# A change to a kernel

A Trainium2 kernel in Tile. Each change is traced through the code before it is run; then its result is given, and at the end why.

## The inputs

From the reference program:

~~~python
D_MODEL = 1024
BATCH = 1
SEQ = 2048
DEPTH = 1
HEAD_DIM = 64
D_MIX = D_MODEL
RG_WIDTH = 3 * D_MIX // 8
HG_WIDTH = 3 * D_MIX // 8
SC_WIDTH = D_MIX - RG_WIDTH - HG_WIDTH
RG_HEADS = RG_WIDTH // HEAD_DIM
HG_HEADS = HG_WIDTH // HEAD_DIM
RG_CONV = 4
SC_CONV = 3
FFN_CONV = 3
RG_C = 8.0
HG_CHUNK = 64
D_FF = 2816
PLE_DIM = 256
EPS = 1e-6
PROJ_SIZES = [RG_WIDTH, RG_WIDTH,
              HG_WIDTH, HG_WIDTH, HG_WIDTH, HG_WIDTH,
              SC_WIDTH, SC_WIDTH, SC_WIDTH]
N_PROJ = sum(PROJ_SIZES)
PROJ_SPLITS = [int(s) for s in np.cumsum(PROJ_SIZES)[:-1]]
kernel_name = 'hymba_style_rglru_hgrn2_shortconv_hybrid'
_drawn_inputs = setup_inputs
def setup_inputs(seed: int = 0) -> dict:
    key = jax.random.key(seed)
    ks = jax.random.split(key, 24)
    n = jax.random.normal
    f32 = jnp.float32
    u = jax.random.uniform(ks[10], (DEPTH, RG_WIDTH), f32, 0.9, 0.999)
    a0 = u ** (1.0 / RG_C)
    rg_lambda = jnp.log(a0) - jnp.log1p(-a0)
    return {
        'x': n(ks[0], (BATCH, SEQ, D_MODEL), f32),
        'p': n(ks[1], (DEPTH, BATCH, SEQ, PLE_DIM), f32),
        'norm_mix_gain': 1.0 + 0.02 * n(ks[2], (DEPTH, D_MODEL), f32),
        'w_in': n(ks[3], (DEPTH, D_MODEL, N_PROJ), f32) * D_MODEL ** -0.5,
        'rg_conv_w': n(ks[4], (DEPTH, RG_CONV, RG_WIDTH), f32) * RG_CONV ** -0.5,
        'rg_conv_b': 0.01 * n(ks[5], (DEPTH, RG_WIDTH), f32),
        'rg_w_r': n(ks[6], (DEPTH, RG_HEADS, HEAD_DIM, HEAD_DIM), f32) * HEAD_DIM ** -0.5,
        'rg_b_r': 0.01 * n(ks[7], (DEPTH, RG_HEADS, HEAD_DIM), f32),
        'rg_w_i': n(ks[8], (DEPTH, RG_HEADS, HEAD_DIM, HEAD_DIM), f32) * HEAD_DIM ** -0.5,
        'rg_b_i': 0.01 * n(ks[9], (DEPTH, RG_HEADS, HEAD_DIM), f32),
        'rg_lambda': rg_lambda,
        'hg_lower_bounds': 0.1 * n(ks[11], (DEPTH, HG_WIDTH), f32),
        'sc_conv_w': n(ks[12], (DEPTH, SC_CONV, SC_WIDTH), f32) * SC_CONV ** -0.5,
        'mix_out_gain': 1.0 + 0.02 * n(ks[13], (DEPTH, D_MIX), f32),
        'w_out': n(ks[14], (DEPTH, D_MIX, D_MODEL), f32) * D_MIX ** -0.5,
        'norm_ffn_gain': 1.0 + 0.02 * n(ks[15], (DEPTH, D_MODEL), f32),
        'ffn_w_up': n(ks[16], (DEPTH, D_MODEL, 2 * D_FF), f32) * D_MODEL ** -0.5,
        'ffn_conv_w': n(ks[17], (DEPTH, FFN_CONV, 2 * D_FF), f32) * FFN_CONV ** -0.5,
        'ffn_w_down': n(ks[18], (DEPTH, D_FF, D_MODEL), f32) * D_FF ** -0.5,
        'ple_w_proj': n(ks[19], (DEPTH, PLE_DIM, D_MODEL), f32) * PLE_DIM ** -0.5,
        'ple_w_gate': n(ks[20], (DEPTH, D_MODEL, D_MODEL), f32) * D_MODEL ** -0.5,
        'final_norm_gain': 1.0 + 0.02 * n(ks[21], (D_MODEL,), f32),
    }
def setup_inputs(seed=0):
    import zlib
    import numpy as np
    out = dict(_drawn_inputs(seed))
    spreads = {}
    factors = {'rg_b_r': 23.712,
     'rg_b_i': 8.0,
     'mix_out_gain': 4.031,
     'norm_ffn_gain': 5.063,
     'final_norm_gain': 7.536}
    for name, (base, spread) in spreads.items():
        noise = np.random.default_rng([zlib.crc32(name.encode()), seed]).standard_normal(out[name].shape)
        drawn = base * np.exp(spread * noise) if base else spread * noise
        out[name] = __import__('jax').numpy.asarray(drawn.astype(out[name].dtype))
    for name, factor in factors.items():
        out[name] = (out[name] * factor).astype(out[name].dtype)
    return out
~~~

## The kernel

This version passes the check below.

~~~python
from contextlib import ExitStack
import numpy as np
import concourse.bass as bass
import concourse.tile as tile
from concourse import mybir
from concourse._compat import with_exitstack
F32 = mybir.dt.float32
F32R = mybir.dt.float32r
I32 = mybir.dt.int32
AF = mybir.ActivationFunctionType
ALU = mybir.AluOpType
AX = mybir.AxisListType
P = 128
SEQ = 2048
NH = 2
TH = SEQ // NH
CH = 512
NC = TH // CH
D = 1024
KD = D // P
DFF = 2816
NJ = DFF // P
PLE = 256
NP = PLE // P
EPS = 1e-6
C = 64
NL = 6
JG = 4
VCOLS = [("g1", 8), ("g2", 8), ("g3", 8), ("gm", 8), ("rcw", 12), ("rcb", 3), ("rbr", 3), ("rbi", 3),
         ("lam", 3), ("hlb", 3), ("scw", 6), ("fcw", 132)]
VOFF = {}
NV = 0
for _n, _w in VCOLS:
    VOFF[_n] = NV
    NV += _w
KIDENT, KONES, KBLK = 0, 128, 256
NK = 384
@with_exitstack
def trunk(ctx, tc, xT, pT, w_in, w_out, w_up, w_down, w_pp, w_pg, wr_bd, wi_bd, vecs, consts, masks, out):
    nc = tc.nc
    cp = ctx.enter_context(tc.tile_pool(name="cp", bufs=1))
    wp = ctx.enter_context(tc.tile_pool(name="wp", bufs=3))
    bp = ctx.enter_context(tc.tile_pool(name="bp", bufs=34))
    sp = ctx.enter_context(tc.tile_pool(name="sp", bufs=4))
    mm = ctx.enter_context(tc.tile_pool(name="mm", bufs=2, space=bass.MemoryType.PSUM))
    sm = ctx.enter_context(tc.tile_pool(name="sm", bufs=4, space=bass.MemoryType.PSUM))
    ACT = nc.scalar.activation
    TT = nc.vector.tensor_tensor
    TS = nc.vector.tensor_scalar
    STT = nc.vector.scalar_tensor_tensor
    MUL, ADD, SUB = ALU.mult, ALU.add, ALU.subtract
    MM = nc.tensor.matmul
    uid = [0]
    last_act = [None]
    def nm(s):
        uid[0] += 1
        return f"{s}_{uid[0]}"
    def t4(name="t4", dt=F32):
        return bp.tile([P, TH], dt, tag="b", name=nm(name))
    def split_chunk(src, name, eng=None):
        t = t4(name, F32R)
        split(t[:, :CH], t[:, CH:], src, eng)
        return t
    def t2(name="t2"):
        return sp.tile([P, CH], F32, tag="t2", name=nm(name))
    def ps2(name="ps2"):
        return mm.tile([P, TH], F32, tag="mm", name=nm(name))
    def ps1(n=CH, name="ps1"):
        return sm.tile([P, n], F32, tag="sm", name=nm(name))
    def cks(c):
        return slice(c * CH, (c + 1) * CH)
    wlist = []
    def ffn_order():
        ev = []
        groups = [list(range(j0, min(j0 + JG, NJ))) for j0 in range(0, NJ, JG)]
        for gi, js in enumerate(groups):
            for i, j in enumerate(js):
                ev.append(("up", j, None))
                if gi > 0 and i == (0 if gi < len(groups) - 1 else len(js) - 1):
                    ev.append(("down", gi - 1, groups[gi - 1]))
        ev.append(("down", len(groups) - 1, groups[-1]))
        return ev
    def kc(w):
        return w.rearrange("p k c -> p (k c)")
    IN_UNITS = [9, 6, 12, 15, 10, 7, 13, 16, 11, 8, 14, 17, 0, 3, 1, 4, 2, 5, 20, 22, 18, 21, 23, 19]
    for _ in range(NH):
        wlist += [kc(w_in[m]) for m in IN_UNITS]
        wlist += [kc(w_out[m]) for _ in range(NC) for m in range(KD)]
        for ev, i, js in ffn_order():
            if ev == "up":
                wlist += [kc(w_up[i]), kc(w_up[NJ + i])]
            else:
                per = KD // len(js)
                for m0 in range(0, KD, per):
                    wlist.append(w_down[m0 : m0 + per, :, js[0] : js[-1] + 1, :].rearrange("m p j c -> p m (j c)"))
        wlist += [kc(w_pg[m]) for _ in range(NC) for m in range(KD)]
    wq = []
    wpos = [0]
    def w_issue():
        if wpos[0] >= len(wlist):
            return
        src = wlist[wpos[0]]
        wpos[0] += 1
        w = wp.tile([P, 2, D], F32R, tag="w", name=nm("w"))
        raw = wp.tile([P, D], F32, tag="wr", name=nm("wr"), bufs=2)
        dst = raw
        if len(src.shape) == 3:
            dst = dst.rearrange("p (a b) -> p a b", b=src.shape[2])
        nc.sync.dma_start(dst, src)
        split(w[:, 0, :], w[:, 1, :], raw)
        wq.append(w)
    def w_next(ahead=2):
        while len(wq) <= ahead and wpos[0] < len(wlist):
            w_issue()
        return wq.pop(0)
    def split(hi, lo, src, eng=None):
        last_act[0] = ACT(hi, src, AF.Copy)
        (eng or nc.vector).tensor_tensor(lo, src, hi.bitcast(F32), op=SUB)
    def wsl(w, k):
        return w[:, 0, k * P : (k + 1) * P], w[:, 1, k * P : (k + 1) * P]
    def mm3(ps, wk, rk, start, stop):
        MM(ps, wk[0], rk[0], start=start, stop=False)
        MM(ps, wk[0], rk[1], start=False, stop=False)
        MM(ps, wk[1], rk[0], start=False, stop=stop)
    def hsl(t):
        return t[:, :CH], t[:, CH:]
    def proj_gen(ps, w, hs, order=None, k0=0, k1=KD):
        order = order or list(range(KD))
        for i in range(k0, k1):
            k = order[i]
            mm3(ps, wsl(w, k), hsl(hs[k]), i == 0, i == len(order) - 1)
            yield
    def run(g):
        for _ in g:
            pass
    kt = cp.tile([P, NK], F32, name="kt")
    ident = kt[:, KIDENT : KIDENT + P]
    onecol = kt[:, KONES : KONES + 1]
    blk = kt[:, KBLK : KBLK + P]
    vt = cp.tile([P, NV], F32, name="vt")
    def vec(name, i):
        o = VOFF[name] + i
        return vt[:, o : o + 1]
    epsc = cp.tile([P, 1], F32, name="epsc")
    class Norm:
        def __init__(self):
            self.sqs = []
        def add(self, src, last=False, big=False):
            sq = t4("sq")[:, :CH] if big else t2("sq")
            ACT(sq, src, AF.Square)
            if self.sqs and not last:
                TT(self.sqs[0], self.sqs[0], sq, op=ADD)
            else:
                self.sqs.append(sq)
        def rstd(self):
            pm = ps1(4, "pm")
            n = len(self.sqs)
            for t in range(4):
                for i, sq in enumerate(self.sqs):
                    MM(pm[:, t : t + 1], sq[:, t * P : (t + 1) * P], onecol, start=i == 0, stop=i == n - 1)
            v = sp.tile([P, 16], F32, tag="tiny", name=nm("v"), bufs=4)
            m, r, s, u = (v[:, 4 * i : 4 * i + 4] for i in range(4))
            TS(m, pm, 1.0 / D, EPS, op0=MUL, op1=ADD)
            ACT(s, m, AF.Sqrt)
            nc.vector.reciprocal(r, s)
            TT(u, r, r, op=MUL)
            TT(u, u, m, op=MUL)
            TS(u, u, -0.5, 1.5, op0=MUL, op1=ADD)
            TT(r, r, u, op=MUL)
            self.r = r
        def bcast(self):
            pr = ps1(name="pr")
            for t in range(4):
                MM(pr[:, t * P : (t + 1) * P], self.r[:, t : t + 1].to_broadcast([P, P]), ident, start=True, stop=True)
            return pr
    def head_norm(y, gain, scale=1.0):
        sq = t4("sqh")
        ACT(sq, y, AF.Square, scale=scale)
        yield
        for c in range(NC):
            pm = ps1(name="pmh")
            MM(pm, blk, sq[:, cks(c)], start=True, stop=True)
            ACT(sq[:, cks(c)], pm, AF.Ln, bias=epsc)
        ACT(sq, sq, AF.Exp, scale=-0.5)
        STT(y, y, gain, sq, op0=MUL, op1=MUL)
    ms = cp.tile([P, 64], F32, name="ms")
    nc.vector.memset(ms, 0.0)
    lam = vt[:, VOFF["lam"] : VOFF["lam"] + 3]
    c_neg, c_y, c_s, c_s2, c_p, nc8, pc8 = (ms[:, 3 * i : 3 * i + 3] for i in range(7))
    lbw, lbs, hlb, hom = (ms[:, 24 + 3 * i : 27 + 3 * i] for i in range(4))
    g8 = ms[:, 40:43]
    def derived():
        TS(c_neg, lam, -1.0, None, op0=MUL)
        TT(c_y, lam, c_neg, op=ALU.min)
        ACT(c_y, c_y, AF.Exp)
        hl = vt[:, VOFF["hlb"] : VOFF["hlb"] + 3]
        TT(lbw, hl, hl, op=SUB)
        ACT(lbw, lbw, AF.Exp)
        nc.vector.reciprocal(lbs, lbw)
        TT(lbw, lbw, lbs, op=MUL)
        TT(hlb, lbw, lbw, op=SUB)
        TS(hom, hlb, -1.0, 1.0, op0=MUL, op1=ADD)
        TS(c_s, c_y, 2.0, None, op0=ADD)
        nc.vector.reciprocal(c_s2, c_s)
        TT(c_s, c_y, c_s2, op=MUL)
        TT(c_s2, c_s, c_s, op=MUL)
        nc.vector.memset(c_p, 1.0 / 17)
        for i in (15, 13, 11, 9, 7, 5, 3, 1):
            TT(c_p, c_p, c_s2, op=MUL)
            TS(c_p, c_p, 1.0 / i, None, op0=ADD)
        TT(c_p, c_p, c_s, op=MUL)
        TS(c_neg, c_neg, 0.0, None, op0=ALU.max)
        STT(c_p, c_p, 2.0, c_neg, op0=MUL, op1=ADD)
        TS(pc8, c_p, 8.0, None, op0=MUL)
        TS(nc8, c_p, -8.0, None, op0=MUL)
        TS(g8, vt[:, VOFF["gm"] + 3 : VOFF["gm"] + 6], 0.125, None, op0=MUL)
    rgw = cp.tile([P, 2, 3, P], F32, name="rgw")
    mk = cp.tile([P, NL, C], I32, name="mk")
    utail = cp.tile([P, 3, 3], F32, name="utail")
    ctail = cp.tile([P, 2, 2], F32, name="ctail")
    ftail = cp.tile([P, 2 * NJ, 2], F32, name="ftail")
    hcar = cp.tile([P, 3], F32, name="hcar")
    scar = cp.tile([P, 3, C], F32, name="scar")
    def conv(dst, src, taps, bias, tail, first, last):
        n = len(taps)
        if bias is None:
            ACT(dst, src, AF.Copy, scale=taps[0])
        else:
            ACT(dst, src, AF.Identity, scale=taps[0], bias=bias)
        for d in range(1, n):
            STT(dst[:, d:TH], src[:, 0 : TH - d], taps[d], dst[:, d:TH], op0=MUL, op1=ADD)
            if not first:
                STT(dst[:, 0:d], tail[:, n - 1 - d : n - 1], taps[d], dst[:, 0:d], op0=MUL, op1=ADD)
        if not last:
            nc.vector.tensor_copy(tail, src[:, TH - n + 1 : TH])
    def h_apply(dst, xs, gain, pr, pool=()):
        for k in range(KD):
            s = t2("hx")
            STT(s, xs[k], vec(gain, k), pr, op0=MUL, op1=MUL)
            dst[k] = split_chunk(s, "h", nc.gpsimd if k in pool else None)
            yield
    def stats_stream(hf, c):
        n = Norm()
        for k in range(KD):
            s = t2("xs")
            nc.gpsimd.dma_start(s, xT[k, :, hf * TH + c * CH : hf * TH + (c + 1) * CH])
            n.add(s)
        n.rstd()
        return n
    def stats_stream(hf, c):
        n = Norm()
        for k in range(KD):
            s = t2("xs")
            nc.gpsimd.dma_start(s, xT[k, :, hf * TH + c * CH : hf * TH + (c + 1) * CH])
            n.add(s)
        n.rstd()
        return n
    nc.vector.memset(epsc, EPS)
    warm = cp.tile([P, 1], F32, name="warm")
    ACT(warm, epsc, AF.Sqrt)
    h = [[None] * KD for _ in range(NC)]
    x0 = [[], []]
    def x0_load(c):
        for k in range(0, KD, 2):
            t = t4("x0")
            nc.sync.dma_start(t.rearrange("p (k t) -> p k t", k=2), xT[k : k + 2, :, cks(c)].rearrange("k p t -> p k t"))
            x0[c] += [t[:, :CH], t[:, CH:]]
    x0_load(0)
    nc.sync.dma_start(kt, consts)
    w_issue()
    nc.sync.dma_start(vt, vecs)
    x0_load(1)
    w_issue()
    norms = [Norm(), Norm()]
    for k in range(KD):
        norms[0].add(x0[0][k])
    norms[0].rstd()
    for i, _ in enumerate(h_apply(h[0], x0[0], "g1", norms[0].bcast(), (1, 3, 5, 7))):
        norms[1].add(x0[1][i])
    norms[1].rstd()
    for i, _ in enumerate(h_apply(h[1], x0[1], "g1", norms[1].bcast(), (1, 3, 5, 7))):
        pass
    with tc.issue_after(last_act[0].ins):
        derived()
    nc.scalar.dma_start(mk, masks)
    nc.scalar.dma_start(rgw[:, 0], wr_bd)
    nc.scalar.dma_start(rgw[:, 1], wi_bd)
    nc.vector.memset(hcar, 0.0)
    nc.vector.memset(scar, 0.0)
    for hf in range(NH):
        first, last = hf == 0, hf == NH - 1
        T0 = hf * TH
        mx = tc.alloc_tile_pool(name=f"mx{hf}", bufs=1)
        accs, qzs = [], []
        for i in range(NC):
            t = mx.tile([P, 8, P], F32, name=nm("acc"))
            nc.gpsimd.memset(t, 0.0)
            accs.append(t)
        for i in range(2):
            t = mx.tile([P, 8, 2, C], F32, name=nm("qz"))
            nc.gpsimd.memset(t, 0.0)
            qzs.append(t)
        y = [None] * KD
        z = {}
        def hg_f(j, ps):
            f, K = t4("f"), t4("K")
            ACT(f, ps, AF.Sigmoid)
            TS(f, f, hom[:, j : j + 1], hlb[:, j : j + 1], op0=MUL, op1=ADD)
            TS(K, f, -1.0, 1.0, op0=MUL, op1=ADD)
            T = t4("T")
            tl = [f]
            o = 0
            for l in range(NL):
                n = TH >> (l + 1)
                src = tl[-1].rearrange("p (n two) -> p n two", two=2)
                dst = T[:, o : o + n]
                TT(dst, src[:, :, 0], src[:, :, 1], op=MUL)
                tl.append(dst)
                o += n
            z["K", j], z["T", j] = K, tl
        def hg_q(j, ps):
            Q, dv = t4("Q"), t4("dv")
            ACT(Q, ps, AF.Silu)
            TT(dv, Q, z["K", j], op=MUL)
            TT(Q, Q, z["T", j][0], op=MUL)
            z["Q", j], z["dv", j] = Q, dv
        def hg_v(j, ps):
            v = t4("v")
            ACT(v, ps, AF.Copy)
            z["v", j] = v
        def hg_g(j, ps):
            sg = t4("sg")
            ACT(sg, ps, AF.Silu)
            z["sg", j] = sg
        def rg_u(j, ps):
            u = t4("u")
            conv(u, ps, [vec("rcw", j * 4 + 3 - d) for d in range(4)], vec("rcb", j), utail[:, j, :], first, last)
            z["u", j] = u
        def rg_g(j, ps):
            g = t4("ge")
            ACT(g, ps, AF.Gelu_apprx_tanh)
            z["ge", j] = g
        def sc_c(j, ps):
            cc = t4("cc")
            ACT(cc, ps, AF.Copy)
            z["cc", j] = cc
        def sc_v(j, ps):
            cc, yt = z["cc", j], t4("ysc")
            TT(cc, cc, ps, op=MUL)
            conv(yt, cc, [vec("scw", j * 3 + 2 - d) for d in range(3)], None, ctail[:, j, :], first, last)
            z["y", j] = yt
        def sc_b(j, ps):
            TT(z["y", j], z["y", j], ps, op=MUL)
        EVAC = [(9, hg_f), (6, hg_q), (12, hg_v), (15, hg_g), (0, rg_u), (3, rg_g), (20, sc_c), (22, sc_v), (18, sc_b)]
        def evac(m, ps):
            for b0, fn in EVAC:
                if b0 <= m < b0 + (3 if b0 < 18 else 2):
                    fn(m - b0, ps)
        done = [0]
        def gemm():
            ws, pss = [w_next(), w_next()], [ps2("pz"), ps2("pz")]
            for c in range(NC):
                for i in range(2):
                    yield from proj_gen(pss[i][:, cks(c)], ws[i], h[c])
                    if c == NC - 1:
                        evac(IN_UNITS[i], pss[i])
                        done[0] += 1
            for m in IN_UNITS[2:]:
                w, ps = w_next(), ps2("pz")
                for c in range(NC):
                    yield from proj_gen(ps[:, cks(c)], w, h[c])
                evac(m, ps)
                done[0] += 1
        G = gemm()
        def fill(n):
            for _ in range(n):
                if next(G, 1) == 1:
                    return
        def fill_to(units):
            while done[0] < units and next(G, 1) is None:
                pass
        def weave(chain, units, steps):
            quanta = (units - done[0]) * NC * KD
            i = 0
            for _ in chain:
                i += 1
                fill(max(0, round(quanta * i / steps) - round(quanta * (i - 1) / steps)))
            fill_to(units)
        def hg_chain(j):
            K, Q, dv, v, tl = (z[n, j] for n in ("K", "Q", "dv", "v", "T"))
            for c in range(NC):
                pd = ps1(name="pd")
                MM(pd, blk, dv[:, cks(c)], start=True, stop=True)
                STT(dv[:, cks(c)], v[:, cks(c)], 64.0, pd, op0=MUL, op1=MUL)
            for l in range(NL):
                hb = 1 << l
                n = TH // (2 * hb)
                qz = qzs[l % 2]
                Kv = K.rearrange("p (n two h) -> p n two h", two=2, h=hb)
                Qv = Q.rearrange("p (n two h) -> p n two h", two=2, h=hb)
                Tv = tl[l].rearrange("p (n two) -> p n two", two=2)
                for hd in range(2):
                    rows = slice(hd * C, (hd + 1) * C)
                    ACT(qz[rows, :, hd, :].rearrange("p a (n h) -> p a n h", h=hb),
                        Q[rows, :].rearrange("p (a n two h) -> p a n two h", a=8, two=2, h=hb)[:, :, :, 1, :], AF.Copy)
                TT(Qv[:, :, 1, :], Qv[:, :, 1, :], Tv[:, :, 0:1].to_broadcast([P, n, hb]), op=MUL)
                yield
                pls = []
                for c in range(NC):
                    pl = ps1(name="pl")
                    for t in range(4):
                        tk = c * CH + t * P
                        MM(pl[:, t * P : (t + 1) * P], K[:, tk : tk + P], qz[:, c * 4 + t].rearrange("p a b -> p (a b)"),
                           start=True, stop=True)
                    pls.append(pl)
                TT(Kv[:, :, 0, :], Kv[:, :, 0, :], Tv[:, :, 1:2].to_broadcast([P, n, hb]), op=MUL)
                for c in range(NC):
                    av = accs[c].rearrange("p a (n two h) -> p a n two h", two=2, h=hb)[:, :, :, 1, :]
                    mv = mk[:, l, :].rearrange("p (n h) -> p n h", h=hb)[:, None, :, :].to_broadcast([P, 8, C // hb, hb])
                    nc.vector.copy_predicated(av, mv, pls[c].rearrange("p (a n h) -> p a n h", a=8, h=hb))
            yield
            prevS = scar[:, j, :]
            for c in range(NC):
                vT, kT = t2("vT"), t2("kT")
                for src, dst in ((v, vT), (K, kT)):
                    pt = ps1(name="pt")
                    for t in range(4):
                        tk = c * CH + t * P
                        nc.tensor.transpose(pt[:, t * P : (t + 1) * P], src[:, tk : tk + P], ident)
                    ACT(dst, pt, AF.Copy)
                yield
                pu = [ps1(4 * C, "pu"), ps1(4 * C, "pu")]
                for n in range(8):
                    t, rows = n // 2, slice((n % 2) * C, (n % 2) * C + C)
                    for hd in range(2):
                        cols = slice(t * P + hd * C, t * P + (hd + 1) * C)
                        MM(pu[n % 2][hd * C : (hd + 1) * C, t * C : (t + 1) * C], kT[rows, cols], vT[rows, cols],
                           start=True, stop=True)
                S = mx.tile([P, 8, C], F32, tag="S", name=nm("S"), bufs=2)
                Sin = []
                for n in range(8):
                    Sin.append(prevS)
                    STT(S[:, n, :], prevS, tl[NL][:, c * 8 + n : c * 8 + n + 1],
                        pu[n % 2][:, (n // 2) * C : (n // 2 + 1) * C], op0=MUL, op1=ADD)
                    prevS = S[:, n, :]
                pi = ps1(name="pi")
                for t in range(4):
                    for hd in range(2):
                        MM(pi[hd * C : (hd + 1) * C, t * P : (t + 1) * P], vT[:, t * P + hd * C : t * P + (hd + 1) * C],
                           accs[c][:, t * 2 + hd, :], start=True, stop=True)
                TT(dv[:, cks(c)], dv[:, cks(c)], pi, op=ADD)
                yield
                po = ps1(name="po")
                for n in range(8):
                    for hd in range(2):
                        rows = slice(hd * C, (hd + 1) * C)
                        MM(po[rows, n * C : (n + 1) * C], Sin[n][rows, :],
                           Q[rows, c * CH + n * C : c * CH + (n + 1) * C], start=True, stop=True)
                TT(dv[:, cks(c)], dv[:, cks(c)], po, op=ADD)
            if not last:
                nc.vector.tensor_copy(scar[:, j, :], prevS)
            yield from head_norm(dv, g8[:, j : j + 1], 0.125)
            TT(dv, dv, z["sg", j], op=MUL)
            y[3 + j] = dv
        def rg_chain(j):
            u = z["u", j]
            gates = [t4("r"), t4("ig")]
            for c in range(NC):
                for gi, bname in ((0, "rbr"), (1, "rbi")):
                    pg = ps1(name="pg")
                    MM(pg, rgw[:, gi, j, :], u[:, cks(c)], start=True, stop=True)
                    ACT(gates[gi][:, cks(c)], pg, AF.Sigmoid, bias=vec(bname, j))
            r, ig = gates
            a = t4("a")
            ACT(a, r, AF.Exp, scale=nc8[:, j : j + 1])
            ACT(r, r, AF.Tanh, scale=pc8[:, j : j + 1])
            TT(u, u, ig, op=MUL)
            yield
            ACT(ig, a, AF.Square)
            STT(r, ig, 1.0, r, op0=ADD, op1=MUL)
            ACT(r, r, AF.Sqrt)
            TT(u, u, r, op=MUL)
            nc.vector.tensor_tensor_scan(u, a, u, 0.0 if first else hcar[:, j : j + 1], op0=MUL, op1=ADD)
            if not last:
                nc.vector.tensor_copy(hcar[:, j : j + 1], u[:, TH - 1 : TH])
            TT(u, u, z["ge", j], op=MUL)
            yield
            yield from head_norm(u, vec("gm", j))
            y[j] = u
        def sc_chain(j):
            yield
            yield from head_norm(z["y", j], vec("gm", 6 + j))
            y[6 + j] = z["y", j]
        fill_to(4)
        weave(hg_chain(0), 8, 12)
        weave(hg_chain(1), 12, 12)
        weave(hg_chain(2), 16, 12)
        weave(rg_chain(0), 18, 3)
        weave(rg_chain(1), 20, 3)
        weave(rg_chain(2), 22, 3)
        weave(sc_chain(0), 24, 2)
        mx.release()
        order = [3, 4, 5, 0, 1, 2, 6, 7]
        ys = [[None] * KD for _ in range(NC)]
        def ysplit(k):
            for c in range(NC):
                ys[c][k] = split_chunk(y[k][:, cks(c)], "ys")
        for k in order[:-1]:
            ysplit(k)
        x = [None] * KD
        h = [[None] * KD for _ in range(NC)]
        def out_evac(c, m, ps, n):
            xr = t2("xr")
            nc.gpsimd.dma_start(xr, xT[m, :, T0 + c * CH : T0 + (c + 1) * CH])
            if c == 0:
                x[m] = t4("x")
            TT(x[m][:, cks(c)], xr, ps, op=ADD)
            n.add(x[m][:, cks(c)], m == KD - 1)
        def h2_apply(c, pr, pool=()):
            return h_apply(h[c], [x[k][:, cks(c)] for k in range(KD)], "g2", pr, pool)
        norms = [Norm(), Norm()]
        happ = iter(())
        for c in range(NC):
            for m0 in range(0, KD, 2):
                ps = ps2("po2")
                pr2 = [ps[:, cks(0)], ps[:, cks(1)]]
                if c == 0 and m0 == 0:
                    chain = sc_chain(1)
                    next(chain)
                    ws = [w_next(), w_next()]
                    g = [proj_gen(pr2[i], ws[i], [ys[c][k] or y[3] for k in range(KD)], order, 0, KD - 1) for i in range(2)]
                    next(chain)
                    run(g[0])
                    run(chain)
                    ysplit(7)
                    run(g[1])
                    for i in range(2):
                        run(proj_gen(pr2[i], ws[i], ys[c], order, KD - 1, KD))
                        out_evac(c, m0 + i, pr2[i], norms[c])
                else:
                    for i in range(2):
                        g = proj_gen(pr2[i], w_next(), ys[c], order)
                        for q, _ in enumerate(g):
                            if q % 4 == 1:
                                next(happ, None)
                        out_evac(c, m0 + i, pr2[i], norms[c])
                        if c == 1 and m0 == 0:
                            if i == 0:
                                norms[0].rstd()
                            else:
                                happ = h2_apply(0, norms[0].bcast())
        run(happ)
        ff = tc.alloc_tile_pool(name=f"ff{hf}", bufs=5)
        acts = {}
        def up(j, head=False):
            ms_ = (j, NJ + j)
            ws, pss = [None] * 2, [None] * 2
            gu = [None] * 2
            def cv(i):
                m = ms_[i]
                t = t4("gu") if i == 0 else ff.tile([P, TH], F32, tag="ff", name=nm("u"))
                conv(t, pss[i], [vec("fcw", m * 3 + 2 - d) for d in range(3)], None, ftail[:, m, :], first, last)
                gu[i] = t
            if head:
                for i in range(2):
                    ws[i], pss[i] = w_next(), ps2("pu2")
                run(proj_gen(pss[0][:, cks(0)], ws[0], h[0]))
                norms[1].rstd()
                run(proj_gen(pss[1][:, cks(0)], ws[1], h[0], None, 0, 4))
                run(h2_apply(1, norms[1].bcast(), (1, 3, 5, 7)))
                run(proj_gen(pss[1][:, cks(0)], ws[1], h[0], None, 4, 8))
                for i in range(2):
                    run(proj_gen(pss[i][:, cks(1)], ws[i], h[1]))
                    cv(i)
            else:
                for i in range(2):
                    ws[i], pss[i] = w_next(), ps2("pu2")
                    for c in range(NC):
                        run(proj_gen(pss[i][:, cks(c)], ws[i], h[c]))
                    cv(i)
            g, u = gu
            ACT(g, g, AF.Silu)
            TT(g, g, u, op=MUL)
            hi, lo = t4("ahi", F32R), t4("alo", F32R)
            split(hi, lo, g)
            acts[j] = (hi, lo)
        xs = [[None] * KD for _ in range(NC)]
        def xsplit(c, k):
            xs[c][k] = split_chunk(x[k][:, cks(c)], "xs")
        def down_one(js, w, mi, m, c):
            n = len(js)
            ps = ps1(name="pdn")
            for i, j in enumerate(js):
                mm3(ps, wsl(w, mi * n + i), [a[:, cks(c)] for a in acts[j]], i == 0, i == n - 1)
            TT(x[m][:, cks(c)], x[m][:, cks(c)], ps, op=ADD)
        def down(js, end):
            per = KD // len(js)
            if not end:
                for m0 in range(0, KD, per):
                    w = w_next()
                    for mi in range(per):
                        for c in range(NC):
                            down_one(js, w, mi, m0 + mi, c)
            else:
                ws = [w_next() for _ in range(KD // per)]
                for c in range(NC):
                    for m in range(KD):
                        down_one(js, ws[m // per], m % per, m, c)
                        xsplit(c, m)
        evs = ffn_order()
        for i, (ev, k, js) in enumerate(evs):
            if ev == "up":
                up(k, i == 0)
            else:
                down(js, i == len(evs) - 1)
            if i == len(evs) // 2 and not last:
                nstats = [stats_stream(hf + 1, c) for c in range(NC)]
        ff.release()
        pl = tc.alloc_tile_pool(name=f"pl{hf}", bufs=1)
        pws = []
        for i in range(2):
            raw = wp.tile([P, D], F32, tag="wr", name=nm("wr"), bufs=2)
            hi, lo = (pl.tile([P, D], F32R, name=nm("pw")) for _ in range(2))
            nc.sync.dma_start(raw.rearrange("p (m a) -> p m a", m=4), w_pp[4 * i : 4 * i + 4].rearrange("m p k c -> p m (k c)"))
            split(hi, lo, raw)
            pws.append((hi, lo))
        def finish(c, n):
            pr = n.bcast()
            for m in range(KD):
                s = t4("o")[:, :CH] if last and c == 1 else pl.tile([P, CH], F32, tag="o", name=nm("o"), bufs=2)
                STT(s, x[m][:, cks(c)], vec("g3", m), pr, op0=MUL, op1=MUL)
                nc.sync.dma_start(out[m, :, T0 + c * CH : T0 + (c + 1) * CH], s)
                yield
        fnorm = [Norm(), Norm()]
        hn = [[None] * KD for _ in range(NC)]
        todo = iter(())
        for c in range(NC):
            raw, phi, plo = t4("pr"), t4("ph", F32R), t4("pl", F32R)
            nc.sync.dma_start(raw.rearrange("p (k t) -> p k t", k=NP), pT[:, :, T0 + c * CH : T0 + (c + 1) * CH].rearrange("k p t -> p k t"))
            split(phi, plo, raw)
            if c == 1 and not last:
                xn = []
                for k in range(KD):
                    t = t4("xn")
                    nc.gpsimd.dma_start(t, xT[k, :, T0 + TH : T0 + 2 * TH])
                    xn.append(t)
                h0 = h_apply(hn[0], [t[:, cks(0)] for t in xn], "g1", nstats[0].bcast(), (1, 3, 5, 7))
            for m in range(KD):
                pp = ps1(name="pp")
                for k in range(NP):
                    wk = [a[:, ((m % 4) * NP + k) * P : ((m % 4) * NP + k + 1) * P] for a in pws[m // 4]]
                    mm3(pp, wk, (phi[:, cks(k)], plo[:, cks(k)]), k == 0, k == NP - 1)
                ps = ps2("pgt")[:, :CH]
                for q, _ in enumerate(proj_gen(ps, w_next(), xs[c])):
                    if q % 4 == 1:
                        next(todo, None)
                g = t2("g")
                ACT(g, ps, AF.Sigmoid)
                TT(g, g, pp, op=MUL)
                TT(x[m][:, cks(c)], x[m][:, cks(c)], g, op=ADD)
                fnorm[c].add(x[m][:, cks(c)], m == KD - 1)
                if c == 1 and m == 0:
                    fnorm[0].rstd()
                if c == 1 and m == 1:
                    todo = zip(finish(0, fnorm[0]), h0 if not last else range(99))
        run(todo)
        if not last:
            run(h_apply(hn[1], [t[:, cks(1)] for t in xn], "g1", nstats[1].bcast(), (1, 3, 5, 7)))
        fnorm[1].rstd()
        run(finish(1, fnorm[1]))
        pl.release()
        h = hn
def _tiles(w, nk):
    k, m = w.shape
    return np.ascontiguousarray(w.reshape(nk, P, m // P, P).transpose(2, 1, 0, 3))
def _cols(v):
    return v.reshape(-1, P).T
def _consts():
    k = np.zeros((P, NK), np.float32)
    k[:, KIDENT : KIDENT + P] = np.eye(P)
    k[:, KONES : KONES + P] = 1.0
    for i in range(2):
        k[i * 64 : i * 64 + 64, KBLK + i * 64 : KBLK + i * 64 + 64] = 1.0 / 64
    s = np.arange(P)[:, None]
    mk = np.zeros((P, NL, C), np.int32)
    for l in range(NL):
        hb = 1 << l
        i = np.arange(C)[None, :]
        t = (i // hb) * 2 * hb + hb + i % hb
        mk[:, l, :] = (s // (2 * hb) == t // (2 * hb)) & (s % (2 * hb) < hb)
    return k, mk
def kernel(**inputs):
    import concourse.bacc as _bacc
    from concourse.bass_utils import run_bass_kernel_spmd as _run
    a = {k: np.asarray(v) for k, v in inputs.items()}
    def blockdiag(w):
        o = np.zeros((P, 3, P), np.float32)
        for i in range(6):
            r = (i % 2) * 64
            o[r : r + 64, i // 2, r : r + 64] = w[0, i]
        return o
    def taps(w):
        n, c = w.shape
        return w.reshape(n, c // P, P).transpose(2, 1, 0).reshape(P, -1)
    parts = {
        "g1": _cols(a["norm_mix_gain"][0]), "g2": _cols(a["norm_ffn_gain"][0]), "g3": _cols(a["final_norm_gain"]),
        "gm": _cols(a["mix_out_gain"][0]), "rcw": taps(a["rg_conv_w"][0]), "rcb": _cols(a["rg_conv_b"][0]),
        "rbr": _cols(a["rg_b_r"][0].reshape(-1)), "rbi": _cols(a["rg_b_i"][0].reshape(-1)),
        "lam": _cols(a["rg_lambda"][0]), "hlb": _cols(a["hg_lower_bounds"][0]), "scw": taps(a["sc_conv_w"][0]),
        "fcw": taps(a["ffn_conv_w"][0]),
    }
    consts, masks = _consts()
    arrs = [
        ("xT", np.ascontiguousarray(a["x"][0].T).reshape(KD, P, SEQ)),
        ("pT", np.ascontiguousarray(a["p"][0, 0].T).reshape(NP, P, SEQ)),
        ("w_in", _tiles(a["w_in"][0], KD)),
        ("w_out", _tiles(a["w_out"][0], KD)),
        ("w_up", _tiles(a["ffn_w_up"][0], KD)),
        ("w_down", _tiles(a["ffn_w_down"][0], NJ)),
        ("w_pp", _tiles(a["ple_w_proj"][0], NP)),
        ("w_pg", _tiles(a["ple_w_gate"][0], KD)),
        ("wr_bd", blockdiag(a["rg_w_r"])),
        ("wi_bd", blockdiag(a["rg_w_i"])),
        ("vecs", np.ascontiguousarray(np.concatenate([parts[n] for n, _ in VCOLS], 1))),
        ("consts", consts),
        ("masks", masks),
    ]
    nc = _bacc.Bacc("TRN2", target_bir_lowering=False, num_devices=1)
    arrays, args = {}, []
    for n, v in arrs:
        arrays["in_" + n] = v
        args.append(nc.dram_tensor("in_" + n, v.shape, mybir.dt.from_np(v.dtype), kind="ExternalInput").ap())
    args.append(nc.dram_tensor("out_y", (KD, P, SEQ), F32, kind="ExternalOutput").ap())
    with tile.TileContext(nc) as tc:
        trunk(tc, *args)
    r = _run(nc, [arrays], core_ids=[0])
    o = r.results[0]["out_y"]
    return np.ascontiguousarray(o.reshape(D, SEQ).T).reshape(1, SEQ, D)
~~~

## The check

Each version is built for the chip and then run in the instruction-level simulator with its race detector on. The run must end, and the outputs must be finite and agree with the reference within bounds. A version can fail by a data race, a semaphore race, a deadlock, NaN or inf, wrong values, a read of memory that it has not written, or a refusal by the build. The simulator fills memory that was never written with NaN and refuses most reads of bytes that still belong to an earlier tile. Tile gives a tile its slot at its first write; tiles of one tag take their slots in the order in which the code first writes them, while other ready work may be reordered; a deadlock over slots is found when the kernel is built. The race detector takes semaphore waits and drains, with what follows from them, as order. Queue order serves between TensorE's matmuls and transposes, except in the row-tile case below; on another engine it does not order a compute instruction's write after an earlier compute instruction's read, whatever the distance. It also counts as data races, when nothing orders them, two engines on one PSUM bank and 32-partition quadrant, reads included; two matmuls from different row tiles of one tiling mode into one bank and quadrant; and two Pool instructions in which different Q7 cores both read or both write the same 16 partitions, the cores being counted from each operand's start partition. A wait on an engine's compute instruction covers its earlier compute instructions. Most reads of SBUF or PSUM bytes last written under another tensor's name are refused, padding included.

## Change 1, to the kernel above

~~~diff
--- before.py
+++ after.py
@@ -25,7 +25,7 @@
 EPS = 1e-6
 C = 64
 NL = 6
-JG = 4
+JG = 3
 VCOLS = [("g1", 8), ("g2", 8), ("g3", 8), ("gm", 8), ("rcw", 12), ("rcb", 3), ("rbr", 3), ("rbi", 3),
          ("lam", 3), ("hlb", 3), ("scw", 6), ("fcw", 132)]
 VOFF = {}
@@ -39,8 +39,8 @@
 def trunk(ctx, tc, xT, pT, w_in, w_out, w_up, w_down, w_pp, w_pg, wr_bd, wi_bd, vecs, consts, masks, out):
     nc = tc.nc
     cp = ctx.enter_context(tc.tile_pool(name="cp", bufs=1))
-    wp = ctx.enter_context(tc.tile_pool(name="wp", bufs=3))
-    bp = ctx.enter_context(tc.tile_pool(name="bp", bufs=34))
+    wp = ctx.enter_context(tc.tile_pool(name="wp", bufs=4))
+    bp = ctx.enter_context(tc.tile_pool(name="bp", bufs=32))
     sp = ctx.enter_context(tc.tile_pool(name="sp", bufs=4))
     mm = ctx.enter_context(tc.tile_pool(name="mm", bufs=2, space=bass.MemoryType.PSUM))
     sm = ctx.enter_context(tc.tile_pool(name="sm", bufs=4, space=bass.MemoryType.PSUM))
@@ -80,6 +80,8 @@
                     ev.append(("down", gi - 1, groups[gi - 1]))
         ev.append(("down", len(groups) - 1, groups[-1]))
         return ev
+    def down_per(js):
+        return {1: 8, 2: 4, 3: 2, 4: 2}[len(js)]
     def kc(w):
         return w.rearrange("p k c -> p (k c)")
     IN_UNITS = [9, 6, 12, 15, 10, 7, 13, 16, 11, 8, 14, 17, 0, 3, 1, 4, 2, 5, 20, 22, 18, 21, 23, 19]
@@ -90,7 +92,7 @@
             if ev == "up":
                 wlist += [kc(w_up[i]), kc(w_up[NJ + i])]
             else:
-                per = KD // len(js)
+                per = down_per(js)
                 for m0 in range(0, KD, per):
                     wlist.append(w_down[m0 : m0 + per, :, js[0] : js[-1] + 1, :].rearrange("m p j c -> p m (j c)"))
         wlist += [kc(w_pg[m]) for _ in range(NC) for m in range(KD)]
@@ -103,11 +105,12 @@
         wpos[0] += 1
         w = wp.tile([P, 2, D], F32R, tag="w", name=nm("w"))
         raw = wp.tile([P, D], F32, tag="wr", name=nm("wr"), bufs=2)
-        dst = raw
+        dst, n = raw, D
         if len(src.shape) == 3:
-            dst = dst.rearrange("p (a b) -> p a b", b=src.shape[2])
+            n = src.shape[1] * src.shape[2]
+            dst = dst[:, :n].rearrange("p (a b) -> p a b", b=src.shape[2])
         nc.sync.dma_start(dst, src)
-        split(w[:, 0, :], w[:, 1, :], raw)
+        split(w[:, 0, :n], w[:, 1, :n], raw[:, :n])
         wq.append(w)
     def w_next(ahead=2):
         while len(wq) <= ahead and wpos[0] < len(wlist):
@@ -260,16 +263,17 @@
     ACT(warm, epsc, AF.Sqrt)
     h = [[None] * KD for _ in range(NC)]
     x0 = [[], []]
-    def x0_load(c):
+    def x_load(xs, hf, c, eng):
+        t0 = hf * TH + c * CH
         for k in range(0, KD, 2):
-            t = t4("x0")
-            nc.sync.dma_start(t.rearrange("p (k t) -> p k t", k=2), xT[k : k + 2, :, cks(c)].rearrange("k p t -> p k t"))
-            x0[c] += [t[:, :CH], t[:, CH:]]
-    x0_load(0)
+            t = t4("xl")
+            eng.dma_start(t.rearrange("p (k t) -> p k t", k=2), xT[k : k + 2, :, t0 : t0 + CH].rearrange("k p t -> p k t"))
+            xs += [t[:, :CH], t[:, CH:]]
+    x_load(x0[0], 0, 0, nc.sync)
     nc.sync.dma_start(kt, consts)
     w_issue()
     nc.sync.dma_start(vt, vecs)
-    x0_load(1)
+    x_load(x0[1], 0, 1, nc.sync)
     w_issue()
     norms = [Norm(), Norm()]
     for k in range(KD):
@@ -558,7 +562,7 @@
             gu = [None] * 2
             def cv(i):
                 m = ms_[i]
-                t = t4("gu") if i == 0 else ff.tile([P, TH], F32, tag="ff", name=nm("u"))
+                t = ff.tile([P, TH], F32, tag="ff", name=nm("gu"))
                 conv(t, pss[i], [vec("fcw", m * 3 + 2 - d) for d in range(3)], None, ftail[:, m, :], first, last)
                 gu[i] = t
             if head:
@@ -594,7 +598,7 @@
                 mm3(ps, wsl(w, mi * n + i), [a[:, cks(c)] for a in acts[j]], i == 0, i == n - 1)
             TT(x[m][:, cks(c)], x[m][:, cks(c)], ps, op=ADD)
         def down(js, end):
-            per = KD // len(js)
+            per = down_per(js)
             if not end:
                 for m0 in range(0, KD, per):
                     w = w_next()
@@ -639,12 +643,10 @@
             nc.sync.dma_start(raw.rearrange("p (k t) -> p k t", k=NP), pT[:, :, T0 + c * CH : T0 + (c + 1) * CH].rearrange("k p t -> p k t"))
             split(phi, plo, raw)
             if c == 1 and not last:
-                xn = []
-                for k in range(KD):
-                    t = t4("xn")
-                    nc.gpsimd.dma_start(t, xT[k, :, T0 + TH : T0 + 2 * TH])
-                    xn.append(t)
-                h0 = h_apply(hn[0], [t[:, cks(0)] for t in xn], "g1", nstats[0].bcast(), (1, 3, 5, 7))
+                xn = [[], []]
+                for i in range(NC):
+                    x_load(xn[i], hf + 1, i, nc.gpsimd)
+                h0 = h_apply(hn[0], xn[0], "g1", nstats[0].bcast(), (1, 3, 5, 7))
             for m in range(KD):
                 pp = ps1(name="pp")
                 for k in range(NP):
@@ -665,7 +667,7 @@
                     todo = zip(finish(0, fnorm[0]), h0 if not last else range(99))
         run(todo)
         if not last:
-            run(h_apply(hn[1], [t[:, cks(1)] for t in xn], "g1", nstats[1].bcast(), (1, 3, 5, 7)))
+            run(h_apply(hn[1], xn[1], "g1", nstats[1].bcast(), (1, 3, 5, 7)))
         fnorm[1].rstd()
         run(finish(1, fnorm[1]))
         pl.release()
~~~

### Trace

1. Hunks in order.
 - `JG` 4→3: FFN groups, event list, `wlist`.
 - `wp` bufs 3→4 (tag "w"); `bp` bufs 34→32 (tag "b", 4 KiB each).
 - New `down_per`, used in `wlist` and in `down`.
 - `w_issue`: partial units of `n` columns.
 - `x0_load` becomes `x_load(xs, hf, c, eng)`: two k-blocks per tile.
 - `cv`: both conv outputs now in tag "ff" (5 slots).
 - `xn`: two lists filled by `x_load` on gpsimd, read by both `h_apply` calls.

2. Space. Tag "w" is `[P, 2, D]` at 4 bytes, 8192 bytes per partition. The fourth buffer adds 8192; two fewer `[P, TH]` tiles remove 2·4096 = 8192. Tag "wr" stays at two 4096-byte slots and the "ff" pool at 5. The SBUF total is unchanged to the byte, and PSUM pools are untouched.

3. Groups. NJ = 22 with JG = 3 gives seven groups of 3 and one of [21]: 22 up + 8 down = 30 events. For gi = 1 (j = 3): up(3), down(0), up(4), up(5). For gi = 7, `len(js) - 1` = 0: up(21), down(6), then down(7). `wlist` and the execution both use `ffn_order()` and `down_per`, so units are popped in the order issued.

4. Unit shapes. Three js: per = 2, four units, source `[P, 2, 384]`, n = 768, and `dst[:, :768]` is rearranged with b = 384, a = 2. Readers use `wsl(w, mi * n + i)`, at most 1·3+2 = 5, columns 640..767. Does anything read beyond 768, where this tile was never written? No; the split also stops at `[:n]`. One js: per = 8, source `[P, 8, 128]`, n = 1024, index mi·1+0 up to 7. For two-dimensional sources n = D. In `(j c)` the slice over j is contiguous with full c, so the merge is valid.

5. End down. `ws = [w_next() for _ in range(KD // per)]` takes one unit; `ws[m // 8]` is `ws[0]`, and `m % 8` = m. Its accumulation has one `mm3`: start on its first matmul, stop on its third. Every (c, m) is visited, so x receives all 22 contributions once.

6. Weight slots. `w_next` keeps two queued after a pop, and at most two units are held by consumers, four live in all. Four slots cover this. The raw tile for `pws` follows queued "wr" tiles, whose splits need only "w" slots freed by the downs; no path leads back to `pws`.

7. Does tag "b" with 32 slots suffice in the FFN? Live: x 8, h 16 = 24. Acts 0..2 take 6; `ahi`/`alo` of up(3) take 2, giving 32. `g` no longer occupies one, since `cv` writes it in "ff". up(4) comes after down(0), whose matmuls free 6. down(0) needs only "sm", "w" and x, so it can run while a later `ahi` waits for a slot. No cycle.

8. End of the FFN: h (16) is last read by up(21). `xsplit` adds up to 16 `xs`: 8 + 16 + acts[21] 2 = 26, with group 6's six tiles making 32 at worst; down(6) frees them without needing any `xs`.

9. "ff" slots: two per up (g, u), released after `TT(g, g, u)` and `split(hi, lo, g)`. Five slots hold two js plus one. If up(4)'s `ahi` waits, it waits on down(0), which reads no "ff" tile.

10. Mixer peak against 32. h 16. Head 0: f, K, T, Q, dv, v, sg = 7. During `weave(hg_chain(0), 8, 12)` head 1 adds 7: 30, and `sqh` makes 31 even with f uncounted as freed. During chain 1: 16 + y 1 + 7 + 7 = 31, but f of head 1 is last read at level l = 0 (`tl[l]`), so it is free well before `sqh`, which brings the count back to 31. Chain 2: 16 + 2 + 7 + 4 (u, ge twice) + 1 = 30. rg 0: 16 + 3 + 6 + 3 + 1 = 29. rg 1: 16 + 4 + 4 + 3 + cc and ysc 2 + 1 = 30. rg 2 and sc 0 are lower. All fit.

11. Output projection. `ys` 16 plus x 8 = 24, with y tiles leaving as they are split. For c = 1, ys[0] is dead, so ys[1] 8 + x 8 + h[0] 8 = 24; adding h[1] after ys[1] frees also gives 24.

12. PLE phase, hf = 0. At c = 1: x 8, xs[1] 8, phi/plo 2, xn 8 = 26. `todo` then writes 8 hn[0] before xs[1] is done (two steps per m from m = 2). Is 26 + 8 = 34 over 32, with held `hx` tiles able to block "t2" order? The new layout answers it: xn[0] has four tiles of two k each, and each is dead after its second `h_apply` step. The count ends at 26 + 8 − 4 = 30 and never passes 31. Before that, the xn loads may wait for xs[0], which c = 0 matmuls free without them. hn[1] afterwards: x 8 + xn[1] 4 + hn 8 + 8 = 28.

13. Next half: x 8 + hn 16 = 24 while z tiles start; `finish(1, ...)` frees x using "o" and "sm" only, so later waits end.

14. `x_load` data. `t0 = hf * TH + c * CH`; with hf + 1 = 1 this gives 1024 and 1536, the columns of the old halves. Two blocks per tile go to `[:, :CH]` and `[:, CH:]`, so `xs[k]` is block k for k = 0..7. `xs +=` extends the passed list in place, before its reads. The inner `i` shadows nothing read later. gpsimd may issue this plain same-dtype DMA; the Trainium skill's DMA page restricts only transposes to the hardware-generated path. In the last half `xn` is neither made nor read.

15. `stats_stream` now fires at i = 15 rather than 14; it uses only "t2", "tiny" and "sm". "tiny" takes nstats twice plus fnorm twice: at most 4 slots, which it has.

16. Weighing: no unordered access is added, since all new tiles are pool tiles with tracked dependencies. The riskiest place is tag "b" at exactly 32 in up(3), closed by `t = ff.tile([P, TH], F32, tag="ff", ...)` taking `g` out; next is hn[0] against xn, closed by the paired tiles. Regrouping changes only fp32 summation order. The forecast is a pass.

Verdict before the run: it passes the check (chance of passing: 90 in 100).

### Result

The version passed the check.

## Why change 1 passed

A near version deadlocked:

~~~text
DeadlockException: Deadlock detected!
Tile alo_490_3858 (needed by I-3860, InstTensorTensor from kernel.py::118) is waiting for a slot of tag 'b' of pool 'bp' (bufs=32); all of that tag's slots are held by ahi_459_3485, ahi_469_3609, ahi_479_3733, ahi_489_3857, alo_460_3486, alo_470_3610, alo_480_3734, gu_484_3791, h_393_3062, h_395_3079, h_401_3107, h_403_3124, h_410_3153, h_412_3170, h_418_3198, h_420_3215, h_442_3375, h_444_3380, h_446_3385, h_448_3390, h_450_3395, h_452_3400, h_454_3405, h_456_3410, x_339_2724, x_342_2733, x_348_2770, x_353_2806, x_359_2843, x_364_2879, x_370_2916, x_375_2952.
[cut]
~~~

From that version to this one:

~~~diff
--- before.py
+++ after.py
@@ -26,5 +26,5 @@
 C = 64
 NL = 6
-JG = 4
+JG = 3
 VCOLS = [("g1", 8), ("g2", 8), ("g3", 8), ("gm", 8), ("rcw", 12), ("rcb", 3), ("rbr", 3), ("rbi", 3),
          ("lam", 3), ("hlb", 3), ("scw", 6), ("fcw", 132)]
@@ -81,4 +81,6 @@
         ev.append(("down", len(groups) - 1, groups[-1]))
         return ev
+    def down_per(js):
+        return {1: 8, 2: 4, 3: 2, 4: 2}[len(js)]
     def kc(w):
         return w.rearrange("p k c -> p (k c)")
@@ -91,5 +93,5 @@
                 wlist += [kc(w_up[i]), kc(w_up[NJ + i])]
             else:
-                per = KD // len(js)
+                per = down_per(js)
                 for m0 in range(0, KD, per):
                     wlist.append(w_down[m0 : m0 + per, :, js[0] : js[-1] + 1, :].rearrange("m p j c -> p m (j c)"))
@@ -104,11 +106,12 @@
         w = wp.tile([P, 2, D], F32R, tag="w", name=nm("w"))
         raw = wp.tile([P, D], F32, tag="wr", name=nm("wr"), bufs=2)
-        dst = raw
+        dst, n = raw, D
         if len(src.shape) == 3:
-            dst = dst.rearrange("p (a b) -> p a b", b=src.shape[2])
+            n = src.shape[1] * src.shape[2]
+            dst = dst[:, :n].rearrange("p (a b) -> p a b", b=src.shape[2])
         nc.sync.dma_start(dst, src)
-        split(w[:, 0, :], w[:, 1, :], raw)
+        split(w[:, 0, :n], w[:, 1, :n], raw[:, :n])
         wq.append(w)
-    def w_next(ahead=3):
+    def w_next(ahead=2):
         while len(wq) <= ahead and wpos[0] < len(wlist):
             w_issue()
@@ -560,5 +563,5 @@
             def cv(i):
                 m = ms_[i]
-                t = t4("gu") if i == 0 else ff.tile([P, TH], F32, tag="ff", name=nm("u"))
+                t = ff.tile([P, TH], F32, tag="ff", name=nm("gu"))
                 conv(t, pss[i], [vec("fcw", m * 3 + 2 - d) for d in range(3)], None, ftail[:, m, :], first, last)
                 gu[i] = t
@@ -596,5 +599,5 @@
             TT(x[m][:, cks(c)], x[m][:, cks(c)], ps, op=ADD)
         def down(js, end):
-            per = KD // len(js)
+            per = down_per(js)
             if not end:
                 for m0 in range(0, KD, per):
~~~

The tight place is tag "b" with `bufs=32` in the FFN. x holds 8 tiles and h holds 16, which leaves 8.

In the near version `JG = 4` and `t4("gu") if i == 0` meet. At the fourth up of the first group, the message's holders are 8 x, 16 h, 4 ahi, 3 alo and `gu_484_3791`: 32. The waiting `alo_490_3858` is the output of the split's subtraction. That subtraction also reads `gu_484_3791`, so it cannot free it. The seven held ahi/alo tiles are freed by `down`, whose `mm3` needs this missing alo as well. That closes the cycle.

Here `t = ff.tile([P, TH], F32, tag="ff", name=nm("gu"))` removes the gu, and `JG = 3` makes a group's acts 6 tiles instead of 8. up(2) ends at 24 + 6 = 30 and up(3) at 32. The ahi of up(4) waits only for `down(0)`, whose acts are complete and which needs no new tag "b" slot; later groups repeat this with their own down.

By count either edit alone would break this cycle (not run). The earlier passing kernel, with `JG = 4` and gu in "b", needed 24 + 6 + 1 + 2 = 33 there and had 34 slots. The deciding rule comes from the code and the message: a full group's acts plus its live temporary must fit beside x and h.

On a chip. No chip run of this version is shown, and a pass in the simulator leaves that open.

The trace in hindsight. The forecast was right. Step 7 decided it: 24 + 6 + 2 = 32, with down(0) ahead of up(4) and needing no new slot in tag "b".

The recount agrees: 30 events, units of 768 columns, four live "w" tiles, 31 at chain 1, 30 after hn[0] with at most 31 on the way.

Step 16 credits the `ff.tile` line alone. `JG = 3` helps equally: with gu still in "b", up(2) would peak at 31, and up(3)'s alo would wait only on down(0) (not run). The pass settles the doubts about tag "b" in steps 8 and 10 to 13 and about the partial units in step 4, for build and simulator.

To carry over. When a change cuts a tag's slots or alters a group size, count the group's last member with its input temporary and both outputs still live, and check that what would free a slot does not itself need the tile that is waiting.
